# A change to a kernel

A Trainium2 kernel in raw Bass. Each change is traced through the code before it is run; then its result is given, and at the end why.

## The inputs

From the reference program:

~~~python
D_MODEL = 1024
BATCH = 1
SEQ = 512
DEPTH = 1
DEC_BATCH = 8
DEC_SEQ = 8
PAST_LEN = 4096
PAGE_SIZE = 128
N_META = 16
NORM_EPS = 1e-6
CONV_A_DIM = D_MODEL
CONV_A_W = 3
SSD_INNER = 2 * D_MODEL
SSD_HEADDIM = 64
SSD_HEADS = SSD_INNER // SSD_HEADDIM
SSD_STATE = 128
SSD_GROUPS = 4
SSD_HPG = SSD_HEADS // SSD_GROUPS
SSD_CONV_W = 4
SSD_CONV_DIM = SSD_INNER + 2 * SSD_GROUPS * SSD_STATE
SSD_CHUNK = 128
IN_DIM = 3 * CONV_A_DIM + SSD_INNER + SSD_CONV_DIM + SSD_HEADS + 2 * D_MODEL
PEER_HEADS = 8
N_KEYS = 128
N_EXPERTS = N_KEYS * N_KEYS
PEER_TOPK = 16
PEER_QDIM = 256
PEER_HALF = PEER_QDIM // 2
PEER_BLOCK = 256
kernel_name = 'hybrid_shortconv_ssd_peer_step'
_drawn_inputs = setup_inputs
def setup_inputs(seed: int = 0) -> dict:
    key = jax.random.key(seed)
    ks = jax.random.split(key, 32)
    f32 = jnp.float32
    nrm = lambda k, shape, scale: jax.random.normal(k, shape, f32) * scale
    dt_init = jnp.exp(jax.random.uniform(ks[10], (DEPTH, SSD_HEADS), f32, math.log(1e-3), math.log(1e-1)))
    return {
        'x_prompt': nrm(ks[0], (BATCH, SEQ, D_MODEL), 1.0),
        'x_sample': nrm(ks[1], (DEC_BATCH, DEC_SEQ, D_MODEL), 1.0),
        'state_conv_a': nrm(ks[2], (DEPTH, DEC_BATCH, CONV_A_W - 1, CONV_A_DIM), 1.0),
        'state_conv_ssd': nrm(ks[3], (DEPTH, DEC_BATCH, SSD_CONV_W - 1, SSD_CONV_DIM), 1.0),
        'state_ssm': nrm(ks[4], (DEPTH, DEC_BATCH, SSD_HEADS, SSD_HEADDIM, SSD_STATE), 0.1),
        'meta_tokens': nrm(ks[5], (N_META, D_MODEL), 1.0),
        'norm_mix_w': 1.0 + nrm(ks[6], (DEPTH, D_MODEL), 0.02),
        'w_in': nrm(ks[7], (DEPTH, D_MODEL, IN_DIM), D_MODEL ** -0.5),
        'conv_a_w': nrm(ks[8], (DEPTH, CONV_A_W, CONV_A_DIM), CONV_A_W ** -0.5),
        'w_a_out': nrm(ks[9], (DEPTH, CONV_A_DIM, D_MODEL), CONV_A_DIM ** -0.5),
        'ssd_conv_w': nrm(ks[11], (DEPTH, SSD_CONV_W, SSD_CONV_DIM), SSD_CONV_W ** -0.5),
        'ssd_conv_b': nrm(ks[12], (DEPTH, SSD_CONV_DIM), 0.01),
        'ssd_dt_bias': dt_init + jnp.log(-jnp.expm1(-dt_init)),
        'ssd_a_log': jnp.log(jax.random.uniform(ks[13], (DEPTH, SSD_HEADS), f32, 1.0, 16.0)),
        'ssd_d': 1.0 + nrm(ks[14], (DEPTH, SSD_HEADS), 0.1),
        'ssd_norm_w': 1.0 + nrm(ks[15], (DEPTH, SSD_INNER), 0.02),
        'w_ssd_out': nrm(ks[16], (DEPTH, SSD_INNER, D_MODEL), SSD_INNER ** -0.5),
        'w_o': nrm(ks[17], (DEPTH, D_MODEL, D_MODEL), D_MODEL ** -0.5),
        'norm_ffn_w': 1.0 + nrm(ks[18], (DEPTH, D_MODEL), 0.02),
        'peer_w_q': nrm(ks[19], (DEPTH, D_MODEL, PEER_HEADS * PEER_QDIM), D_MODEL ** -0.5),
        'peer_sub_keys': nrm(ks[20], (DEPTH, PEER_HEADS, 2, N_KEYS, PEER_HALF), PEER_HALF ** -0.5),
        'peer_u': nrm(ks[21], (DEPTH, N_EXPERTS, D_MODEL), D_MODEL ** -0.5),
        'peer_v': nrm(ks[22], (DEPTH, N_EXPERTS, D_MODEL), PEER_HEADS ** -0.5),
        'norm_final_w': 1.0 + nrm(ks[23], (D_MODEL,), 0.02),
    }
def setup_inputs(seed=0):
    import zlib
    import numpy as np
    out = dict(_drawn_inputs(seed))
    spreads = {}
    factors = {'ssd_conv_b': 3.666, 'ssd_norm_w': 8.775, 'norm_final_w': 24.361, 'norm_ffn_w': 12.853}
    for name, (base, spread) in spreads.items():
        noise = np.random.default_rng([zlib.crc32(name.encode()), seed]).standard_normal(out[name].shape)
        drawn = base * np.exp(spread * noise) if base else spread * noise
        out[name] = __import__('jax').numpy.asarray(drawn.astype(out[name].dtype))
    for name, factor in factors.items():
        out[name] = (out[name] * factor).astype(out[name].dtype)
    return out
~~~

## The kernel

This version passes the check below. Parts that the changes do not touch are left out, as marked.

~~~python
from contextlib import ExitStack
import concourse.bass as bass
from concourse import mybir
ALU = mybir.AluOpType
ACT = mybir.ActivationFunctionType
AX = mybir.AxisListType
F32 = mybir.dt.float32
F32R = mybir.dt.float32r
BF16 = mybir.dt.bfloat16
F16 = mybir.dt.float16
U32 = mybir.dt.uint32
P = 128
D = 1024
KT = D // P
N_META, SEQ = 16, 512
# ... lines 16 to 18 left out
T = TP + TS
HF = T // 2
HP = TP - HF
TK = T - N_META
HK = TK // 2
EPS = 1e-6
HEADS, HEADDIM, STATE = 32, 64, 128
GROUPS, HPG = 4, 8
GW = HPG * HEADDIM
XT = 2 * D // P
CT = XT + 2 * GROUPS
HA, HS = 2, 3
C0 = N_META - 2 * HA
HC = (T - C0) // 2
LA = HA + TP + DEC_B * (HA + DEC_L)
LS = HS + TP + DEC_B * (HS + DEC_L)
CHUNKS = [(0, N_META)] + [(N_META + P * c, P) for c in range(SEQ // P)] + [(TP, TS)]
NC = len(CHUNKS)
# ... lines 37 to 42 stand in the diff
T_ROWS, T_HALF = TK - P, TK - P - HALF
TT = [(T_ROWS, PH)] + [(t, PH) for t in range(0, T_HALF, P)] + [(T_HALF, PH // 2)]
assert T_HALF % P == 0 and T_HALF <= ND
TB = 16
TW_ = TB // 2
NB = ND // TB
SB = 2 * TB
GI = 8
NG = NKEYS // GI
LOWEST = -3.0e38
# ... lines 53 to 59 stand in the diff
UB = [(b + 1) * (TAIL - 1 - M_LEAD) // NB - b * (TAIL - 1 - M_LEAD) // NB for b in range(NB)]
M_BLOCK = [M_LEAD + sum(UB[:b]) for b in range(NB + 1)]
M_GATE = M_BLOCK[-1]
# ... lines 63 to 65 left out
assert sum(UG_FIRST) == UG
UG_ALL = 9
M_RING = M_TILE[3] + 9
PICK_LAG = 4
ROW_LAG = 3
N_PICK = PH * TOPK
N_ROW = N_PICK + N_PICK // SPREAD
DOTS_T = [0, 26, 26, 26, 12]
# ... lines 74 to 82 left out
RECTS = [(0, 1, 16), (1, 4, 8), (4, 8, 4), (8, TOPK, 2)]
PLACES = [sum((b - a) * w for a, b, w in RECTS[:r]) for r in range(len(RECTS) + 1)]
N_CAND = PLACES[-1]
assert all((i + 1) * (w + 1) > TOPK for a, b, w in RECTS for i in range(a, b))
assert all(w == TOPK >> r and PLACES[r] % w == 0 for r, (a, b, w) in enumerate(RECTS))
SEARCH = 6 * 2 * PH * (NKEYS + 192) + 6 * PH * (N_CAND + 192) + 1400 + 2 * 6400
N_DT, N_XBC, N_A, N_Z, N_GB, N_GA, N_AO, N_SO, N_WO, N_WQ = 1, CT, 3 * KT, XT, KT, KT, KT, 2 * KT, KT, 2 * KT
# ... lines 90 to 94 left out
Q_RAW = 4
XR = -(-T // P)
# ... lines 97 to 125 left out
    after = DOTS_U + DOTS_V
    d0 = N_PICK + sum(after[:u + 1])
    return range(d0, d0 + after[u + 1])
def sums_of(i):
    return range(max(i - I_SUM, 0) * N_ROW // (NKEYS - I_SUM), max(i - I_SUM + 1, 0) * N_ROW // (NKEYS - I_SUM))
def rows_in_order():
    use = [(k, M_TILE[j] + (i + 1) * UT[j] // (n + 1))
           for j, n in enumerate(DOTS_T) for i, k in enumerate(range(sum(DOTS_T[:j]), sum(DOTS_T[:j + 1])))]
    use += [(k, M_BLOCK[b] + UB[b]) for b in range(NB) for k in dots_of(b)]
    use += [(k, TAIL + (k - N_PICK) * 2 * GI // (N_ROW - N_PICK)) for k in range(N_PICK, N_ROW)]
# ... lines 136 to 142 stand in the diff
def slot_of(j):
    if j < J_RING:
        return j % UG
# ... lines 146 to 158 left out
def trunk(nc, xT, x_rows, units, keys, cols, heads, hist_a, hist_s, ssm_in, rows_u, rows_v,
# ... lines 160 to 165 left out
    with ExitStack() as ctx:
        def at(name, off, shape, dt=F32):
# ... lines 168 to 172 left out
        def sem(name):
            return ctx.enter_context(nc.semaphore(name))
# ... lines 175 to 193 left out
        iota = const("iota", [P, P])
# ... lines 195 to 205 left out
        R_HT = pos[0]
        R_RING = R_HT + 2 * KT * TW
        R_XS = R_RING + (RAW + 4) * 4 * D
# ... lines 209 to 246 left out
        rows = [at(f"rows{i}", R1 + i * 4 * D, [P, D]) for i in range(XR - 1)]
# ... lines 248 to 268 left out
        qu = at("qu", R_MA, [P, Q_RAW, TK])
        sgb = at("sgb", R_X, [P, KT, TK])
        n_hi = at("n_hi", R_XS, [P, XT, T], F32R)
        zb = [at(f"zb{i}", R_X + 4 * i * TW, [P, 4, TK]) for i in range(2)]
        n_lo = at("n_lo", R_HT, [P, XT, T], F32R)
        sqg = [at(f"sqg{i}", R_HT + (XT - 2 + i) * TW, [P, TK]) for i in range(2)]
        mt = [at(f"mt{i}", R_TMP + i * TW, [P, TK]) for i in range(2)]
        q = at("q", R_XS, [P, 2 * PH, TK])
# ... lines 277 to 296 stand in the diff
        assert max(tpos[0], R1 + 2 * GI * ND * 4) <= R_UG and R_UG + 5 * 4 * D <= R_X
        late, lpos = stack(A_HIST)
        e_hi0 = late("e_hi0", [P, D], F32R)
        dots = late("dots", [P, N_ROW])
        eid = late("eid", [P, N_ROW], U32)
        coef = at("coef", R_HT + 2 * KT * 4 * TK, [P, N_ROW])
        pick0 = at("pick0", R_XS + 2 * KT * 4 * TK, [P, N_ROW])
        assert 8 * KT * TK + 4 * N_ROW <= 2 * KT * TW
# ... lines 305 to 330 left out
        ps = ctx.enter_context(nc.psum_tensor("ps", [P, 8, 512], F32))
# ... lines 332 to 356 left out
        s_unit = sem("unit_used")
# ... lines 358 to 369 left out
        s_qs = sem("queries_scaled")
# ... lines 371 to 384 left out
        s_h = sem("normed_split")
# ... lines 386 to 427 left out
        s_q = sem("queries_ready")
        s_key = sem("keys_loaded")
        s_sc = sem("scores_ready")
        s_scs = sem("scores_copied")
        s_be = sem("softmax_shifted")
        s_bx = sem("softmax_exp")
        s_pk = sem("picks_ready")
        s_pkT = sem("picks_turned")
# ... lines 436 to 445 left out
        s_scf = sem("scores_read")
        s_ehi = sem("expert_weights_hi")
        s_gp = sem("sample_columns_ready")
        s_hr = sem("sample_rows_ready")
        s_eid = sem("expert_ids_ready")
# ... lines 451 to 491 left out
        def _(sp_):
            sp_.dma_start(col[:], cols).then_inc(s_col, 16)
# ... lines 494 to 497 left out
            for i in range(XR):
                sp_.dma_start(rows[i][:], x_rows[:, i]).then_inc(s_xt[i], 16)
            sp_.dma_start(raw[:, 2, :], units[2]).then_inc(ld[2], 16)
            sp_.dma_start(hd[:, 0:2], heads).then_inc(s_in, 16)
# ... lines 502 to 531 left out
        def _(pool):
            chain = [0]
            def link(ins):
                chain[0] += 1
                ins.then_inc(s_pc, 1)
                pool.wait_ge(s_pc, chain[0])
# ... lines 538 to 557 left out
            def split_unit(r, s, landed, used, hi_done):
# ... lines 559 to 561 left out
                pool.sem_inc(s_wbeg, 1)
# ... lines 563 to 571 left out
            for n in range(U_PEER // RAW * RAW, U_PEER):
                split_unit(n % RAW, n % 2, 16 * (n // RAW + 1), n - 1, n + 1)
            def gather(j):
# ... lines 575 to 584 stand in the diff
                    in_offset=bass.IndirectOffsetOnAxis(ap=eid[:, k:k + 1], axis=0)).then_inc(s_ug[SLOT[j]], 16)
            for m in range(2 * NKEYS):
                n = U_PEER + m
                pool.wait_ge(s_ehi, m + 1)
# ... lines 589 to 596 stand in the diff
        def _(pe):
            mm = pe.matmul
            def unit(n, L, mov_hi, mov_lo, k0=0, start=True, stop=True, slot=None, par=None,
# ... lines 600 to 604 left out
                t0 = 0 if all_tokens or mov_hi.shape[2] == TK else N_META
                if n is not None and n in PARKED[N_PRE:N_A]:
                    a, w_, t0 = accc[par], HC, C0
# ... lines 608 to 679 left out
            for n in range(N_RAW, U_PARK + 1):
# ... lines 681 to 687 left out
                if 0 <= c < NC:
                    t0, w = CHUNKS[c]
# ... lines 690 to 697 left out
            for c, (t0, n) in enumerate(CHUNKS):
                sample = c == NC - 1
                for g in range(GROUPS):
# ... lines 701 to 705 left out
                    if ys < 0:
# ... lines 707 to 717 left out
                        mm(S3, bT[0:n, :], xde[0:n, :], start=True, stop=True).then_inc(s_st, 1)
# ... lines 719 to 765 left out
                    if not sample:
                        mm(S3, bT[0:n, :], xde[0:n, :], start=True, stop=True).then_inc(s_st, 1)
# ... lines 768 to 815 left out
            for k in range(KT):
                if k == 6:
                    added_squares(1 + GROUPS)
                elif k == 7:
# ... lines 820 to 822 left out
            part(U_WQ + 1, 0, 4, gu, L + 1)
            spread_out(1 + GROUPS)
            part(U_WQ + 1, 4, KT, gu, L + 1)
# ... lines 826 to 835 stand in the diff
                pe.wait_ge(s_w, U_PEER + 1 + m)
                pe.wait_ge(s_accf[par], half)
                hi, lo = e_hi[c], w_lo[:, (U_PEER + c) % 2, :]
                for k in range(KT):
                    if parts:
                        pe.wait_ge(parts, k + 1)
                    for i, (w, x_) in enumerate(((hi, mov[0]), (hi, mov[1]), (lo, mov[0]))):
                        last = mm(accp[par], w[:, k * P:(k + 1) * P], x_[:, k, t0:t0 + ND],
# ... lines 844 to 847 left out
            def scores(j):
                t0, heads = TT[j]
                for i in range(2 * PH):
                    r, p0, n = i, 0, P
                    if heads < PH:
                        r, p0, n = i % (2 * heads), i // (2 * heads) * HALF, HALF
                    last = mm(ps[p0:p0 + n, 4 + r // 4, r % 4 * P:(r % 4 + 1) * P], q[:, i, t0:t0 + n],
                              key_sb[:, i, :], start=True, stop=True)
                last.then_inc(s_sc, 1)
            def turn_rows(i, columns, out):
                pe.wait_ge(s_gp, i + 1)
                for k in range(KT):
# ... lines 860 to 866 stand in the diff
                    for p_ in parts:
                        n = p_.stop - p_.start
                        to = (1, 0, 2)[i] * P
# ... lines 870 to 882 stand in the diff
                    activations(m)
            def gates(b, par, first):
                pe.wait_ge(s_oh, b + 1)
# ... lines 886 to 939 left out
        def _(act):
            chain = [0]
            def link(ins):
                chain[0] += 1
                ins.then_inc(s_ac, 1)
                act.wait_ge(s_ac, chain[0])
# ... lines 946 to 961 left out
            def hi_parts(r, out, ks=(0, KT)):
                for k in range(*ks):
                    act.wait_ge(s_hf, r * KT + k + 1)
                    act.activation(halves(out[:, k, :]), normed_rows(r, k, out.shape[2]), ACT.Copy).then_inc(s_hhi, 1)
            def unscaled_hi(w, k, out):
                act.activation(out[:, k, :], x[:, k, T - out.shape[2]:], ACT.Copy, scale=c_(w, k)).then_inc(s_uhi, 1)
# ... lines 968 to 991 left out
            for i in range(XR):
                act.wait_ge(s_xt[i], 16)
                act.activation(rows[i][:], rows[i][:], ACT.Square, accum_out=ss0[:, i:i + 1]).then_inc(s_us, 1)
            act.wait_ge(s_unit, 1)
            act.activation(halves(sp[0][:]), acc[0][0:HEADS], ACT.Copy).then_inc(s_accf[0], 1)
# ... lines 997 to 1011 left out
            act.activation(pk[2], pk[1], ACT.Exp, scale=-1.0).then_inc(s_spe, 1)
            act.activation(hd[:, 2:3], hd[:, 1:2], ACT.Exp).then_inc(s_spe, 1)
# ... lines 1014 to 1022 left out
            for j in range(CT + 1):
                if j < CT:
# ... lines 1025 to 1033 left out
                    act.activation(ps_[2][1], ps_[2][0], ACT.Copy).then_inc(s_accf[n % 2], 1)
# ... lines 1035 to 1037 left out
                if j == 0:
                    act.wait_ge(s_sp, 1)
                    act.activation(dq[64:96, :], dq[0:32, :], ACT.Exp).then_inc(s_de, 1)
                    first, rest = to_end(0, T_END), to_end(T_END, T - T_END)
                    act.activation(first, first, ACT.Exp)
                    act.activation(rest, rest, ACT.Exp).then_inc(s_de, 1)
# ... lines 1044 to 1054 left out
                if 0 <= c < NC:
# ... lines 1056 to 1059 left out
                    act.activation(dqT[0:w, c, :], S0[0:w, 0:P], ACT.Copy).then_inc(s_dTs, 1)
# ... lines 1061 to 1077 left out
            for c, (t0, n) in enumerate(CHUNKS):
                sample = c == NC - 1
                for g in range(GROUPS):
# ... lines 1081 to 1088 left out
                    act.activation(seg[0:n, :, 0:n], seg[0:n, :, 0:n], ACT.Exp, scale=-1.0).then_inc(s_exp, 1)
# ... lines 1090 to 1140 left out
            for i in range(KT):
                act.wait_ge(s_vf, i + 1)
                act.activation(kept(v_hi[:, i, :]), kept(v_f), ACT.Copy).then_inc(s_vhi, 1)
# ... lines 1144 to 1170 left out
            for g in range(GROUPS):
                for j in range(4 * g, 4 * g + 4):
                    act.wait_ge(s_nf, j + 1)
                    act.activation(kept(n_hi[:, j, :]), hf[j % 2][:, 0:TK], ACT.Copy).then_inc(s_nhi, 1)
# ... lines 1175 to 1178 left out
            for j in range(KT):
                act.wait_ge(s_mf, j + 1)
                act.activation(m_hi[:, j, :], ma[:, j, :], ACT.Copy).then_inc(s_mhi, 1)
# ... lines 1182 to 1186 left out
            def query_copy(j, out):
                L = U_WQ - L_SHIFT + j
                act.wait_ge(s_unit, U_WQ + j + 1)
                return act.activation(halves(out), acck[L % 2], ACT.Copy)
            def unscaled_query(j):
# ... lines 1192 to 1197 stand in the diff
            unscaled_query(1)
            hi_parts(1, g_hi, (2, 6))
# ... lines 1200 to 1217 stand in the diff
                if j >= N_WQ - HS_:
                    expert_hi(j - (N_WQ - HS_))
            L0 = U_PEER - L_SHIFT
# ... lines 1221 to 1232 left out
                    .then_inc(s_as[b], 16)
            def activated(m):
                gelu(m, m // 2, m % 2, m < 2)
# ... lines 1236 to 1244 stand in the diff
                act.wait_ge(s_pkT, j)
                n = min(P, ND - TT[j][0])
                here = slice(TT[j][0], TT[j][0] + n)
                blocks = slice(TT[j][0] // TB, (TT[j][0] + n) // TB)
                turned_picks = S0[:, 0:3 * P].rearrange("p (a t) -> p a t", a=3)[:, :, 0:n]
                act.activation(keyb[:, blocks].rearrange("p b i t -> p i b t"),
                               turned_picks[:, 0:2].rearrange("p i (b t) -> p i b t", t=TB), ACT.Copy)
# ... lines 1252 to 1268 stand in the diff
                B, part_ = b // 2, b % 2
                act.wait_ge(s_gm, b + 1)
                if B >= 2 and part_ == 0:
                    act.wait_ge(s_gs[pair_half(B)], 16 * GQ * (B // 2))
                act.activation(gt[:, pair_half(B), :, part_ * TB:(part_ + 1) * TB],
                               ps[:, 4:8, :].rearrange("p a (t i) -> p i (a t)", i=P),
                               ACT.Copy, scale=1.0 / PART).then_inc(s_gt, 1)
# ... lines 1276 to 1292 left out
            act.wait_ge(s_hr, 2)
# ... lines 1294 to 1300 left out
            def act_part(g, u, first=False):
# ... lines 1302 to 1307 left out
                act.activation(prod[u % 2], abuf[:, u // 4, u % 4, :], ACT.Copy).then_inc(s_ap, 1)
            def hi_part(g, u, par):
                act.wait_ge(s_pm, g * GI + u + 1)
                act.activation(p_hi[par][:, u, :], prod[u % 2], ACT.Copy).then_inc(s_phi, 1)
            for u in range(GI):
                gelu(TAIL + u, (TAIL + u) // 2, u % 2)
                if u == 0:
                    act.wait_ge(s_gt, NB)
                    for hb in range(2):
                        act.activation(gbuf[:, hb, NB // 2 - 1], gt[:, 1, hb * (GI // 2):(hb + 1) * (GI // 2), :],
                                       ACT.Copy).then_inc(s_gc, 1)
                expert_hi(TAIL + u + HS_)
                if u == 3:
                    act.wait_ge(s_ud, N_PICK)
# ... lines 1322 to 1355 left out
            act.activation(dots[:], dots[:], ACT.Gelu).then_inc(s_act, 1)
# ... lines 1357 to 1362 left out
            act.activation(osb[:].rearrange("p (a t) -> p a t", a=2), acc_rows, ACT.Copy).then_inc(s_osb, 1)
# ... lines 1364 to 1381 left out
        def _(dve):
            chain = [0]
            def link(ins):
                chain[0] += 1
                ins.then_inc(s_dc, 1)
                dve.wait_ge(s_dc, chain[0])
            tt_, ts_, stt = dve.tensor_tensor, dve.tensor_scalar, dve.scalar_tensor_tensor
# ... lines 1389 to 1400 left out
            def rsqrt(r, scale):
# ... lines 1402 to 1404 left out
                ts_(v, turned[0:nq], scale, EPS, ALU.mult, ALU.add).then_inc(s_vt, 1)
                inverse_root(r, v, i, w)
                diagonals(nq, NT, i).then_inc(s_diag, 1)
            def normed(r, w, out_lo, out_hi, beside=None):
                n = out_lo.shape[2]
                for k in range(KT + 1):
                    if k < KT:
                        if k >= 2:
                            dve.wait_ge(s_h, r * KT + k - 1)
                        stt(normed_rows(r, k, n), halves(x[:, k, T - n:]), c_(w, k), inv[:, :, 0:n // 2],
                            ALU.mult, ALU.mult).then_inc(s_hf, 1)
                    if k:
# ... lines 1417 to 1419 left out
                        tt_(halves(out_lo[:, i, :]), normed_rows(r, i, n), halves(out_hi[:, i, :].bitcast(F32)),
                            ALU.subtract).then_inc(s_h, 1)
# ... lines 1422 to 1434 left out
            ts_(v, ss0, 1.0 / D, EPS, ALU.mult, ALU.add).then_inc(s_vt, 1)
# ... lines 1436 to 1483 left out
            tt_(sample_view(to_end(TP, TS)), cs[:, :, DEC_L - 1:DEC_L].to_broadcast([HEADS, DEC_B, DEC_L]), cs,
                ALU.subtract).then_inc(s_sp, 1)
            def decay_tables():
# ... lines 1487 to 1498 left out
                dve.sem_inc(s_ds, 1)
# ... lines 1500 to 1514 left out
            def head_rows(s):
                t0, n = CHUNKS[s // GROUPS]
                h0 = s % GROUPS * HPG
# ... lines 1518 to 1524 left out
            for c, (t0, n) in enumerate(CHUNKS):
                sample = c == NC - 1
                mask = smask[:].rearrange("p b r -> p (b r)") if sample else causal[0:n, 0:n]
                for g in range(GROUPS):
# ... lines 1529 to 1561 left out
                    tt_(wT[0:n, :, 0:n], seg[0:n, :, 0:n],
                        cbm[0:n, 0:n].unsqueeze(1).to_broadcast([n, HPG, n]), ALU.mult).then_inc(s_wT, 1)
# ... lines 1564 to 1566 left out
                    if sample:
# ... lines 1568 to 1570 left out
                        tt_(ysb[0:n, :], ysb[0:n, :], S1[0:n, :], ALU.add).then_inc(s_ysb, 1)
# ... lines 1572 to 1578 left out
                    else:
# ... lines 1580 to 1586 left out
                        tt_(xg, xg, S2.rearrange("p (j q) -> p j q", j=4), ALU.add).then_inc(s_y2, 1)
# ... lines 1588 to 1591 left out
                        tt_(st, st, S3, ALU.add).then_inc(s_state, 1)
                    if sample:
# ... lines 1594 to 1598 left out
                        for q_ in range(4):
                            pq = prev[:, (2 * g + q_ // 2) % 3, q_ % 2::2, :]
                            dve.wait_ge(s_sst, 4 * g + q_ + 1)
                            tt_(pq, pq, pair_banks[q_ % 2], ALU.add).then_inc(s_snew, 1)
                        dve.wait_ge(s_snew, 4 * (g + 1))
                        dve.sem_inc(s_state, 1)
            dve.wait_ge(s_y2, (NC - 1) * GROUPS)
            def v_low(i):
                dve.wait_ge(s_vhi, i + 1)
                tt_(kept(v_lo[:, i, :]), kept(v_f), kept(v_hi[:, i, :]).bitcast(F32), ALU.subtract).then_inc(s_v, 1)
# ... lines 1609 to 1611 left out
            for i in range(KT):
# ... lines 1613 to 1616 left out
                C, X, B = (cxb[cxb_of(i)][:, a, :] for a in range(3))
                dve.wait_ge(s_cxb[cxb_of(i)], 16 * ((i + 1) // 2) if i else 16)
                tt_(line_a[:, W0:HA + TP], C[:, C0:TP], X[:, C0:TP], ALU.mult)
                tt_(sample_view(line_a[:, HA + TP:])[:, :, HA:], sample_view(C[:, TP:]),
                    sample_view(X[:, TP:]), ALU.mult).then_inc(s_la, 1)
# ... lines 1622 to 1644 left out
            def group_add(g, j):
# ... lines 1646 to 1649 left out
                tt_(a, a, ssp[:, :, 0:HK], ALU.add).then_inc(s_sga, 1)
# ... lines 1651 to 1665 left out
            for g in range(GROUPS):
                dve.wait_ge(s_inv, 2 + g)
                for j in range(4 * g, 4 * g + 5):
# ... lines 1669 to 1675 left out
                    if j > 4 * g:
                        i = j - 1
                        dve.wait_ge(s_nhi, i + 1)
                        tt_(kept(n_lo[:, i, :]), hf[i % 2][:, 0:TK], kept(n_hi[:, i, :]).bitcast(F32),
                            ALU.subtract).then_inc(s_n, 1)
# ... lines 1681 to 1683 left out
            for j in range(KT):
# ... lines 1685 to 1689 left out
                dve.sem_inc(s_accf[L % 2], 1)
                tt_(ma[:, j, :], ma[:, j, :], mt[j % 2][:], ALU.add).then_inc(s_mf, 1)
                dve.wait_ge(s_mhi, j + 1)
                tt_(m_lo[:, j, :], ma[:, j, :], m_hi[:, j, :].bitcast(F32), ALU.subtract).then_inc(s_m, 1)
            dve.wait_ge(s_xr, 16)
            def add_squares(r, k):
                dve.wait_ge(s_sq, XT + KT * (r - GROUPS - 1) + k + 1)
                if k == 1:
                    tt_(sqa[:, 0:TK], squares_of(XT), squares_of(XT + 1), ALU.add).then_inc(s_sqa, 1)
                else:
                    dve.wait_ge(s_sqa, (KT - 2) * (r - GROUPS - 1) + k - 1)
                    tt_(sqa[:, 0:TK], sqa[:, 0:TK], squares_of(XT + k), ALU.add).then_inc(s_sqa, 1)
            for j in range(KT):
# ... lines 1703 to 1706 left out
                dve.sem_inc(s_accf[L % 2], 1)
                dve.sem_inc(s_x1, 1)
# ... lines 1709 to 1714 left out
            dve.wait_ge(s_inv, 2 + GROUPS)
            normed(1, "ffn", g_lo, g_hi)
            dve.wait_ge(s_unit, U_WQ + Q_RAW)
# ... lines 1718 to 1724 stand in the diff
            tt_(g_sum[:], *sample_cols, ALU.add).then_inc(s_gp, 1)
            dve.wait_ge(s_out, 48)
            def top16(vals, idx, src, rows, cols, step):
                for i in range(rows):
                    last = dve.max(vals[:, i, 0:8], src[:, i, :])
                    step(cols)
                link(last)
                for i in range(rows):
                    dve.max_index(idx[:, i, 0:8], vals[:, i, 0:8], src[:, i, :])
                    last = dve.match_replace(src[:, i, :], vals[:, i, 0:8], src[:, i, :], LOWEST)
                    step(3 * cols)
                link(last)
                for i in range(rows):
                    last = dve.max(vals[:, i, 8:16], src[:, i, :])
                    step(cols)
                link(last)
                for i in range(rows):
                    last = dve.max_index(idx[:, i, 8:16], vals[:, i, 8:16], src[:, i, :])
                    step(cols)
                link(last)
# ... lines 1745 to 1748 left out
            def row_dot(k):
                rows = row_landed(k)
                dve.tensor_tensor_reduce(rows, rows, h_rows if k < N_PICK else h_spread, 1.0, 0.0, ALU.mult, ALU.add, dots[:, k:k + 1])\
                    .then_inc(s_ud, 1)
            def row_sum(k):
                rows = row_landed(N_ROW + k)
                a = acc_rows if k < N_PICK else acc_spread
                if k % N_PICK:
                    dve.wait_ge(s_ud, PLACE[N_ROW + k])
                    stt(a, rows, coef[:, k:k + 1], a, ALU.mult, ALU.add).then_inc(s_ud, 1)
                else:
                    ts_(a, rows, coef[:, k:k + 1], None, ALU.mult).then_inc(s_ud, 1)
            def one_hots(b, par, due=()):
                if b >= 2:
                    dve.wait_ge(s_gm, b - 1)
                shape = [P, 2, TW_, P, 2]
                across = iota2[:].unsqueeze(1).to_broadcast([P, 2 * TW_, P, 2])
                keys_ = keyb[:, b].rearrange("p i (a c) -> p (i a) c", c=2).unsqueeze(2)\
# ... lines 1767 to 1769 left out
                tt_(oh[:, par, 1:3].rearrange("p i a k c -> p (i a) k c"), across, keys_, ALU.is_equal).then_inc(s_eq, 1)
                for k in due[0:1]:
                    row_dot(k)
                dve.wait_ge(s_eq, b + 1)
                tt_(oh[:, par, 0:2], plain, weights, ALU.mult).then_inc(s_oh, 1)
                for k in due[1:]:
                    row_dot(k)
            def parted_weights(j):
                dve.wait_ge(s_pks, j)
                here = slice(TT[j][0], min(TT[j][0] + P, ND))
# ... lines 1780 to 1798 stand in the diff
                               pair[:, :, 0, a:b].unsqueeze(3).to_broadcast(rect),
                               pair[:, :, 1, 0:w].unsqueeze(2).to_broadcast(rect), ALU.add)
                link(last)
                step(1400 * heads // 8)
                top16(best, besti[:].rearrange("p (h k) -> p h k", h=PH), cand, heads, N_CAND + 192, step)
# ... lines 1804 to 1814 stand in the diff
                link(ts_(lev, place, PLACES[1], None, ALU.is_ge))
                link(stt(lev, place, PLACES[2], lev, ALU.is_ge, ALU.add))
                link(stt(lev, place, PLACES[3], lev, ALU.is_ge, ALU.add))
                link(tt_(lev, widest[:].to_broadcast([P, np_]), lev, ALU.logical_shift_right))
                link(tt_(colm, place, lev, ALU.bitwise_and))
# ... lines 1820 to 1852 stand in the diff
                        own0, pick_0 = i * NX // HALF * HALF + HALF - NX, i * NX % HALF
                        own, here = slice(own0, own0 + NX), slice(pick_0, pick_0 + N_ROW - N_PICK)
                        dve.tensor_copy(pick0[to, N_PICK:], pick[own, 2, here])
                        last = stt(coef[to, N_PICK:], pick[own, 0, here], float(NKEYS), pick[own, 1, here],
                                   ALU.mult, ALU.add)
                    link(last)
                    dve.tensor_copy(eid[:, N_PICK:], coef[:, N_PICK:]).then_inc(s_eid, 1)
                    spread_cols = (a[:, :, ND:T_ROWS].bitcast(F32).unsqueeze(2).to_broadcast([P, KT, SPREAD, NX])
                                   for a in (g_hi, g_lo))
                    tt_(g_spread[:], *spread_cols, ALU.add).then_inc(s_gp, 1)
# ... lines 1863 to 1874 left out
            dve.wait_ge(s_hr, 2)
# ... lines 1876 to 1879 left out
            def add_tile(g, u):
                p_ = (L0 + u) % 2
                dve.wait_ge(s_unit, g * KT + (U_PEER + NKEYS + u + 1))
                xu = x[:, u, N_META:N_META + ND]
                tt_(xu, xu, accp[p_], ALU.add).then_inc(s_x2, 1)
                dve.wait_ge(s_x2, g * KT + u + 1)
                dve.sem_inc(s_accf[p_], 1)
# ... lines 1887 to 1934 left out
            for u in range(KT):
                if u == 2:
                    dve.wait_ge(s_ot, 1)
                    for xk, turned_out in ((x[:, :, T - P:], turned_rows), (x[:, :, T - NS:T - P], turned_spread)):
                        tt_(xk, xk, turned_out, ALU.add).then_inc(s_xs, 1)
# ... lines 1940 to 1950 left out
def inputs_of(x_prompt, x_sample, state_conv_a, state_conv_ssd, state_ssm, meta_tokens, norm_mix_w, w_in,
# ... lines 1952 to 1954 left out
    A = lambda a: np.asarray(a)
# ... lines 1956 to 1981 left out
    keys = np.ascontiguousarray(A(peer_sub_keys)[0].transpose(3, 0, 1, 2).reshape(P, 2 * PH, NKEYS))
    colp = lambda a: A(a).reshape(-1, P).T
    cols = np.ascontiguousarray(np.concatenate([
# ... lines 1985 to 1988 left out
    heads = np.ascontiguousarray(np.tile(np.stack([A(ssd_dt_bias)[0], A(ssd_a_log)[0]], 1), (P // HEADS, 1)))
# ... lines 1990 to 2021 left out
~~~

## The check

Each version is built for the chip and then run in the instruction-level simulator with its race detector on. The run must end, and the outputs must be finite and agree with the reference within bounds. A version can fail by a data race, a semaphore race, a deadlock, NaN or inf, wrong values, a read of memory that it has not written, or a refusal by the build. The simulator fills memory that was never written with NaN and refuses most reads of bytes that still belong to an earlier tile.

## Change 1, to the kernel above

~~~diff
--- before.py
+++ after.py
@@ -37,6 +37,8 @@
 PH, NKEYS, TOPK = 8, 128, 16
 HALF = P // 2
 SPREAD = 4
+PAIR = 2
+PARTS = PH // PAIR
 NX = P // SPREAD
 NS = P + NX
 ND = TK - NS
@@ -53,7 +55,7 @@
 NT = 8
 NQ = T // NT
 TAIL = NKEYS - GI
-UT = [12, 18, 19, 19, 9]
+UT = [4, 20, 20, 20, 10]
 M_TILE = [sum(UT[:j]) for j in range(len(UT) + 1)]
 M_TOP = M_TILE[-1]
 M_LEAD = M_TOP + 2
@@ -136,7 +138,7 @@
     return use + [(N_ROW + k, TAIL + i) for i in range(I_SUM, NKEYS) for k in sums_of(i)]
 ROWS = rows_in_order()
 PLACE = {k: j for j, (k, _) in enumerate(ROWS)}
-M_FIRST = UT[0] + 1
+M_FIRST = 2
 def used_until(j):
     return max(ROWS[j][1] + ROW_LAG, M_FIRST + len(UG_FIRST))
 J_RING = UG + sum(used_until(j) < M_RING for j in range(N_ROW))
@@ -277,20 +279,19 @@
         tk, tpos = stack(R1)
         sc = tk("sc", [P, 2 * PH, NKEYS])
         cand = at("cand", tpos[0], [P, PH, N_CAND])
-        eq = tk("eq", [P, PH, TOPK * TOPK], BF16)
+        eq = tk("eq", [P, 2 * PH, TOPK * TOPK], BF16)
         key_sb = tk("key_sb", [P, 2 * PH, NKEYS])
         top = tk("top", [P, 2 * PH, TOPK])
         topi = tk("topi", [P, 2 * PH, TOPK], U32)
         topf = tk("topf", [P, 2 * PH, TOPK], BF16)
-        keyd = tk("keyd", [P, PH, TOPK], BF16)
+        keyd = tk("keyd", [P, 2 * PH, TOPK], BF16)
         best = tk("best", [P, PH, TOPK])
         besti = tk("besti", [P, PH * TOPK], U32)
         level = tk("level", [P, PH * TOPK], U32)
         widest = tk("widest", [P, 1], U32)
         column = tk("column", [P, PH * TOPK], U32)
         bself = tk("bself", [P, 2, PH * TOPK], BF16)
-        steps = tk("steps", [P, TOPK], BF16)
-        starts = tk("starts", [P, TOPK], BF16)
+        marks = tk("marks", [P, 2, TOPK], BF16)
         sm = tk("sm", [P, 2, PH])
         pick = tk("pick", [P, 3, PH * TOPK])
         R_UG = R1 + 2 * 4 * NKEYS * SB
@@ -575,10 +576,12 @@
                 if row_before(j) is not None:
                     pool.wait_ge(s_ud, row_before(j) + 1)
                 elif j == J_RING:
-                    pool.wait_ge(s_sc, len(TT))
+                    pool.wait_ge(s_sc, PARTS - 1 + len(TT))
                 k = ROWS[j][0]
-                if k == N_PICK:
-                    pool.wait_ge(s_eid, 2)
+                if k < N_PICK and k % (PAIR * TOPK) == 0:
+                    pool.wait_ge(s_eid, k // (PAIR * TOPK) + 1)
+                elif k == N_PICK:
+                    pool.wait_ge(s_eid, PARTS + 1)
                 table, k = (rows_u, k) if k < N_ROW else (rows_v, k - N_ROW)
                 pool.indirect_dma_start(
                     out=ug[SLOT[j]][:], out_offset=None, in_=table,
@@ -589,8 +592,8 @@
                 pool.wait_ge(s_unit, n - 1)
                 pool.tensor_tensor(w_lo[:, n % 2, :], raw[:, n % RAW, :], e_hi[m % HS_].bitcast(F32), ALU.subtract)\
                     .then_inc(s_w, 1)
-                if m == UT[0] + 1:
-                    pool.wait_ge(s_eid, 1)
+                if m == M_FIRST:
+                    pool.wait_ge(s_hr, 1)
                 for j in gathers_after(m):
                     gather(j)
         @block.tensor
@@ -826,10 +829,20 @@
             for j in range(2, Q_RAW):
                 tile(U_WQ + j, L + j, *gu)
             as_ready(U_WQ + Q_RAW, L + Q_RAW, (g_hi, g_lo), s_h, KT)
+            def first_scores(c):
+                if c == 0:
+                    pe.wait_ge(s_key, 16)
+                    pe.wait_ge(s_qs, Q_RAW)
+                else:
+                    pe.wait_ge(s_q, 4 * c + 4 - Q_RAW)
+                for i in range(4 * c, 4 * c + 4):
+                    last = mm(ps[:, 4 + c, i % 4 * P:(i % 4 + 1) * P], q[:, i, T_ROWS:TK], key_sb[:, i, :],
+                              start=True, stop=True)
+                last.then_inc(s_sc, 1)
             for j in range(Q_RAW + 1, N_WQ):
+                if j % 4 == 1:
+                    first_scores(j // 4 - 1)
                 tile(U_WQ + j, L + j, g_hi, g_lo)
-            pe.wait_ge(s_q, N_WQ)
-            pe.wait_ge(s_key, 16)
             L0 = U_PEER - L_SHIFT
             def expert_unit(m, c, half, mov, t0, parts=None):
                 par = (L0 + c) % 2
@@ -860,7 +873,7 @@
                     last = pe.transpose(out[:, k // 4, k % 4 * P:(k % 4 + 1) * P], columns[:, k], ident[:])
                 last.then_inc(s_hr, 1)
             def picks(j):
-                pe.wait_ge(s_scs, min(j + 2, len(TT)))
+                pe.wait_ge(s_scs, PARTS - 1 + min(j + 2, len(TT)))
                 pe.wait_ge(s_pk, j + 1)
                 parts = [slice(0, P)] if TT[j][1] == PH else [slice(0, HALF), slice(HALF, P)]
                 for i in range(3):
@@ -870,13 +883,13 @@
                         last = mm(S0[p_, to:to + n], pick[p_, i, 0:n], ident[p_, p_], start=True, stop=True)
                 last.then_inc(s_pkT, 1)
             turn_rows(0, g_sum[:], h_rows)
-            scores(0)
+            first_scores(PARTS - 1)
             for j in range(len(TT)):
                 for m in range(M_TILE[j], M_TILE[j + 1]):
                     if m == M_TILE[j] + PICK_LAG and j > 1:
                         picks(j - 1)
-                    if m == M_TILE[j] + PICK_LAG + 2 and j + 1 < len(TT):
-                        pe.wait_ge(s_scs, j + 1)
+                    if m == M_TILE[j] + (PICK_LAG + 2 if j else 2) and j + 1 < len(TT):
+                        pe.wait_ge(s_scs, PARTS + j)
                         if j > 1:
                             pe.wait_ge(s_pks, j - 1)
                         scores(j + 1)
@@ -1192,6 +1205,7 @@
                 query_copy(j, qu[:, j, :]).then_inc(s_qu, 1)
                 act.wait_ge(s_qu, j + 1)
                 act.sem_inc(s_accf[(U_WQ - L_SHIFT + j) % 2], 1)
+            act.dma_start(key_sb[:], keys).then_inc(s_key, 16)
             deviation(1 + GROUPS)
             unscaled_query(0)
             hi_parts(1, g_hi, (0, 2))
@@ -1200,18 +1214,27 @@
             unscaled_query(2)
             hi_parts(1, g_hi, (6, KT))
             unscaled_query(3)
-            act.wait_ge(s_h, 2 * KT)
-            act.dma_start(key_sb[:], keys).then_inc(s_key, 16)
             def expert_hi(m, i=None, quads=1):
                 n = U_PEER + m
                 step = 0 if i is None else i * (4 * quads)
                 act.wait_ge(ld[n % RAW], 16 * (n // RAW + 1) + (step * 4 if i is not None else 0))
                 act.wait_ge(s_unit, n - HS_ + 1 + step)
                 act.activation(e_hi[m % HS_], raw[:, n % RAW, :], ACT.Copy).then_inc(s_ehi, 1)
+            def first_scores_out(c):
+                act.wait_ge(s_sc, c + 1)
+                act.activation(sc[:, 4 * c:4 * c + 4].rearrange("p a k -> p (a k)"), ps[:, 4 + c, :],
+                               ACT.Copy).then_inc(s_scs, 1)
+            def first_exp(c):
+                act.wait_ge(s_be, c + 1)
+                act.activation(best[:, 0:PAIR], best[:, 0:PAIR], ACT.Exp).then_inc(s_bx, 1)
             for j in range(Q_RAW, N_WQ):
                 link(query_copy(j, q[:, j, :]))
                 act.sem_inc(s_accf[(U_WQ - L_SHIFT + j) % 2], 1)
                 act.sem_inc(s_q, 1)
+                if j % 4 == 0:
+                    first_scores_out(j // 4 - 1)
+                elif j % 4 == 2:
+                    first_exp(j // 4 - 1)
                 if j == N_WQ - HS_:
                     act.wait_ge(s_out, 48)
                     act.wait_ge(s_qs, Q_RAW)
@@ -1236,9 +1259,8 @@
                 expert_hi(m + HS_)
             def scores_out(j):
                 nb = TT[j][1] // 2
-                act.wait_ge(s_sc, j + 1)
-                if j:
-                    act.wait_ge(s_scf, j)
+                act.wait_ge(s_sc, PARTS + j)
+                act.wait_ge(s_scf, j)
                 act.activation(sc[:, 0:4 * nb].rearrange("p (a b) k -> p a (b k)", a=nb), ps[:, 4:4 + nb, :],
                                ACT.Copy).then_inc(s_scs, 1)
             def picks_out(j):
@@ -1252,17 +1274,19 @@
                 act.activation(partb[:, blocks, 0], turned_picks[:, 2].rearrange("p (b t) -> p b t", t=TB),
                                ACT.Copy, scale=PART)
                 act.activation(wrest[:, here], turned_picks[:, 2], ACT.Copy, scale=PART).then_inc(s_pks, 1)
-            scores_out(0)
+            first_scores_out(PARTS - 1)
             for j in range(len(TT)):
                 m0, n = M_TILE[j], UT[j]
                 heads = TT[j][1]
                 for m in range(m0, m0 + n):
                     if m == m0 + PICK_LAG and j > 1:
                         picks_out(j - 1)
-                    if m == m0 + n // 2 + 2 and j + 1 < len(TT):
+                    if j == 0 and m == n - 1:
+                        first_exp(PARTS - 1)
+                    if m == m0 + (n // 2 + 2 if j else n - 1) and j + 1 < len(TT):
                         scores_out(j + 1)
-                    if m == m0 + 3 * n // 4 + 1:
-                        act.wait_ge(s_be, j + 1)
+                    if j and m == m0 + 3 * n // 4 + 1:
+                        act.wait_ge(s_be, PARTS + j)
                         act.activation(best[:, 0:heads], best[:, 0:heads], ACT.Exp).then_inc(s_bx, 1)
                     activated(m)
             def gates_out(b):
@@ -1718,7 +1742,6 @@
             for j in range(Q_RAW):
                 dve.wait_ge(s_qu, j + 1)
                 link(tt_(halves(q[:, j, :]), halves(qu[:, j, :]), inv[:, :, 0:HK], ALU.mult))
-                dve.sem_inc(s_q, 1)
                 dve.sem_inc(s_qs, 1)
             sample_cols = (g_hi[:, :, T_ROWS:].bitcast(F32), g_lo[:, :, T_ROWS:].bitcast(F32))
             dve.wait_ge(s_h, 2 * KT)
@@ -1780,19 +1803,14 @@
                 blocks = slice(here.start // TB, here.stop // TB)
                 rest = wrest[:, here].rearrange("p (b t) -> p b t", t=TB)
                 link(tt_(partb[:, blocks, 1], rest, partb[:, blocks, 0], ALU.subtract))
-            for j, (t0, heads) in enumerate(TT):
+            def search(scored, h0, heads, step):
                 rows, np_ = 2 * heads, heads * TOPK
-                due = [*range(sum(DOTS_T[:j]), sum(DOTS_T[:j + 1]))]
-                passed = [0]
-                def step(cols):
-                    passed[0] += cols * 8 // heads
-                    if due and passed[0] * (DOTS_T[j] + 1) >= SEARCH * (DOTS_T[j] - len(due) + 1):
-                        row_dot(due.pop(0))
-                dve.wait_ge(s_scs, j + 1)
-                top16(top, topi, sc, rows, NKEYS + 192, step)
-                dve.sem_inc(s_scf, 1)
+                picked = slice(h0 * TOPK, h0 * TOPK + np_)
+                dve.wait_ge(s_scs, scored)
+                top16(top, topi, sc[:, 2 * h0:], rows, NKEYS + 192, step)
+                if h0 + heads == PH or heads == PH // 2:
+                    dve.sem_inc(s_scf, 1)
                 pair = top[:, 0:rows].rearrange("p (h i) k -> p h i k", i=2)
-                shape = [P, heads, TOPK, TOPK]
                 for r, (a, b, w) in enumerate(RECTS):
                     rect = [P, heads, b - a, w]
                     last = tt_(cand[:, 0:heads, PLACES[r]:PLACES[r + 1]].rearrange("p h (i j) -> p h i j", j=w),
@@ -1804,11 +1822,11 @@
                 link(dve.tensor_reduce(sm[:, 0, 0:heads], best[:, 0:heads, 0:1], AX.X, ALU.max))
                 tt_(best[:, 0:heads], best[:, 0:heads], sm[:, 0, 0:heads].unsqueeze(2).to_broadcast([P, heads, TOPK]),
                     ALU.subtract).then_inc(s_be, 1)
-                if j == 0:
-                    dve.tensor_copy(steps[:], iota[:, 0:TOPK])
-                    dve.memset(starts[:, 0:1], 0.0)
+                if scored == 1:
+                    dve.tensor_copy(marks[:, 1], iota[:, 0:TOPK])
+                    dve.memset(marks[:, 0, 0:1], 0.0)
                     for r, (a, b, w) in enumerate(RECTS[1:]):
-                        ts_(starts[:, a:b], iota[:, a:b], float(w), float(PLACES[r + 1] - a * w), ALU.mult, ALU.add)
+                        ts_(marks[:, 0, a:b], iota[:, a:b], float(w), float(PLACES[r + 1] - a * w), ALU.mult, ALU.add)
                     ts_(widest[:], iota_i[:, 0:1], 0, TOPK - 1, ALU.mult, ALU.add)
                     dve.tensor_copy(iota2[:], iota[:].unsqueeze(2).to_broadcast([P, P, 2]))
                 place, lev, colm = (a[:, 0:np_] for a in (besti, level, column))
@@ -1820,33 +1838,45 @@
                 dve.tensor_reduce(bself[:, 0, 0:np_], place.unsqueeze(2), AX.X, ALU.max)
                 dve.tensor_reduce(bself[:, 1, 0:np_], colm.unsqueeze(2), AX.X, ALU.max)
                 link(dve.tensor_copy(topf[:, 0:rows], topi[:, 0:rows]))
-                keyf = topf[:, 0:rows].rearrange("p (h i) k -> p h i k", i=2)
-                dve.tensor_copy(keyd[:, 0:heads, 0:1], keyf[:, :, 0, 0:1])
-                link(tt_(keyd[:, 0:heads, 1:], keyf[:, :, 0, 1:], keyf[:, :, 0, 0:TOPK - 1], ALU.subtract))
+                keyf = topf[:, 0:rows].rearrange("p (h i) k -> p i h k", i=2)
+                keys_ = keyd[:, 0:rows].rearrange("p (i h) k -> p i h k", i=2)
+                dve.tensor_copy(keys_[:, :, :, 0:1], keyf[:, :, :, 0:1])
+                link(tt_(keys_[:, :, :, 1:], keyf[:, :, :, 1:], keyf[:, :, :, 0:TOPK - 1], ALU.subtract))
+                met = eq[:, 0:rows].rearrange("p (i h) (k j) -> p i (h k) j", i=2, j=TOPK)
+                shape = [P, 2, np_, TOPK]
+                link(tt_(met, bself[:, :, 0:np_].unsqueeze(3).to_broadcast(shape),
+                         marks[:].unsqueeze(2).to_broadcast(shape), ALU.is_ge))
+                weighed = eq[:, 0:rows].rearrange("p r (k j) -> p r k j", j=TOPK)
+                link(tt_(weighed, weighed, keyd[:, 0:rows].unsqueeze(2).to_broadcast([P, rows, TOPK, TOPK]), ALU.mult))
+                step(8192 * heads // 8)
+                link(dve.tensor_reduce(pick[:, 0:2, picked], met, AX.X, ALU.add))
+                step(4608 * heads // 8)
+                dve.wait_ge(s_bx, scored)
+                link(dve.tensor_reduce(sm[:, 0, 0:heads], best[:, 0:heads], AX.X, ALU.add))
+                link(dve.reciprocal(sm[:, 1, 0:heads], sm[:, 0, 0:heads]))
+                link(tt_(pick[:, 2, picked].rearrange("p (h k) -> p h k", h=heads), best[:, 0:heads],
+                         sm[:, 1, 0:heads].unsqueeze(2).to_broadcast([P, heads, TOPK]), ALU.mult))
+            for c in range(PARTS):
+                search(c + 1, c * PAIR, PAIR, lambda cols: None)
+                here = slice(c * PAIR * TOPK, (c + 1) * PAIR * TOPK)
+                dve.tensor_copy(pick0[:, here], pick[:, 2, here])
+                link(stt(dots[:, here], pick[:, 0, here], float(NKEYS), pick[:, 1, here], ALU.mult, ALU.add))
+                dve.tensor_copy(eid[:, here], dots[:, here]).then_inc(s_eid, 1)
+            dve.sem_inc(s_pk, 1)
+            dve.wait_ge(s_hr, 1)
+            dve.wait_ge(s_eid, PARTS)
+            for j, (t0, heads) in enumerate(TT[1:], 1):
+                np_ = heads * TOPK
+                due = [*range(sum(DOTS_T[:j]), sum(DOTS_T[:j + 1]))]
+                passed = [0]
+                def step(cols):
+                    passed[0] += cols * 8 // heads
+                    if due and passed[0] * (DOTS_T[j] + 1) >= SEARCH * (DOTS_T[j] - len(due) + 1):
+                        row_dot(due.pop(0))
                 if j > 1:
                     dve.wait_ge(s_pkT, j - 1)
-                e3 = eq[:, 0:heads].rearrange("p h (k j) -> p (h k) j", j=TOPK)
-                e4 = eq[:, 0:heads].rearrange("p h (k j) -> p h k j", j=TOPK)
-                look = ((starts, ALU.is_ge, keyd[:, 0:heads]), (steps, ALU.is_equal, keyf[:, :, 1, :]))
-                for i, (marks, meets, key) in enumerate(look):
-                    link(tt_(e3, bself[:, i, 0:np_].unsqueeze(2).to_broadcast([P, np_, TOPK]),
-                             marks[:].unsqueeze(1).to_broadcast([P, np_, TOPK]), meets))
-                    link(tt_(e4, e4, key.unsqueeze(2).to_broadcast(shape), ALU.mult))
-                    step(4096 * heads // 8)
-                    link(dve.tensor_reduce(pick[:, i, 0:np_], e3, AX.X, ALU.add))
-                    step(2304 * heads // 8)
-                dve.wait_ge(s_bx, j + 1)
-                link(dve.tensor_reduce(sm[:, 0, 0:heads], best[:, 0:heads], AX.X, ALU.add))
-                link(dve.reciprocal(sm[:, 1, 0:heads], sm[:, 0, 0:heads]))
-                link(tt_(pick[:, 2, 0:np_].rearrange("p (h k) -> p h k", h=heads), best[:, 0:heads],
-                         sm[:, 1, 0:heads].unsqueeze(2).to_broadcast([P, heads, TOPK]), ALU.mult))
+                search(PARTS + j, 0, heads, step)
                 dve.sem_inc(s_pk, 1)
-                if j == 0:
-                    dve.tensor_copy(pick0[:, 0:np_], pick[:, 2, 0:np_])
-                    link(stt(coef[:, 0:np_], pick[:, 0, 0:np_], float(NKEYS), pick[:, 1, 0:np_], ALU.mult, ALU.add))
-                    dve.tensor_copy(eid[:, 0:np_], coef[:, 0:np_]).then_inc(s_eid, 1)
-                    dve.wait_ge(s_hr, 1)
-                    dve.wait_ge(s_eid, 1)
                 if heads < PH:
                     for i in range(SPREAD):
                         to = slice(i * NX, (i + 1) * NX)
~~~

### Trace

1. Hunks in diff order.
 - Constants `PAIR = 2`, `PARTS = 4`. `UT` becomes [4,20,20,20,10], sum still 74 against 77−3 = 74 before (12+18+19+19+9 = 77, so the sum falls by 3; corrected in step 2). `M_FIRST = 2`.
 - SBUF stack from R1: `eq` and `keyd` double, and `marks` replaces `steps` and `starts`.
 - Pool gathers: new `s_sc`, `s_eid` and `s_hr` waits.
 - PE: `first_scores` into banks 4+c inside the query loop. `pe.wait_ge(s_q, N_WQ)` and the `s_key` wait leave their old place, and `picks`/`scores` thresholds shift.
 - ACT: the key DMA moves earlier without the `s_h` wait. `first_scores_out` and `first_exp` are added, with new thresholds.
 - DVE: the `s_q` increment is dropped. `search` handles two heads at a time for the first token tile, and ids go through `dots` instead of `coef`.

2. `UT` sums: old 12+18+19+19+9 = 77, new 4+20+20+20+10 = 74. `M_TOP` and everything after it derive from this sum, so no printed constant contradicts it. `M_TILE` = 0,4,24,44,64,74.

3. Space, in bytes per partition from R1. `sc`, `eq` and `key_sb` take 8192 each (24576). `top` and `topi` take 2048, `topf` and `keyd` 1024. `best`, `besti`, `level`, `column` and `bself` take 2560; `widest` 4; `marks` 64; `sm` 64; `pick` 1536. The total is 31876. `R_UG` is R1 + 2*4*128*32 = R1 + 32768, so the assert holds barring large padding. `cand` (8*72*4 = 2304) lies over the start of `eq`; both are used by DVE alone, in sequence. This closes.

4. Semaphore counts. `s_q` now rises 12 times, all from ACT for j = 4..15. `first_scores(c)` waits for 4c: c=1 needs queries 4..7 (4), c=2 needs 8..11 (8), c=3 needs 12..15 (12). Queries 0..3 are covered by `s_qs` at 4. `s_sc` and `s_scs` reach 4 over the parts, then 4+j, matching `PARTS + j`. The ring's `PARTS - 1 + len(TT)` = 8 is the last scores. `s_scf` rises when `h0 + heads == PH` (c=3) and once per later tile, the four-head one included, so `scores_out(j)` at `s_scf >= j` is met.

5. Can the query loop deadlock? At ACT j=4, `first_scores_out(0)` waits `s_sc >= 1`; PE issues that before tile 5 after `s_qs` 4, which needs none of queries 4 to 15. At ACT j=6, `first_exp(0)` needs DVE's first search up to its `s_be` increment, and that part needs only `s_scs` 1 and `s_out` 48. At j=8 and j=12 PE's `first_scores(1)` and `(2)` precede tiles 9 and 13 and need `s_q` 4 and 8, already raised at j=7 and j=11. In tile 0, `first_exp(3)` at m=3 needs `s_scs` 4, given before the loop. No cycle is visible, though the place of the `s_out` DMAs is left out.

6. Is DVE's early `dve.wait_ge(s_pkT, j - 1)` a cycle? For j=2, PE's `picks(1)` runs at m = 24+4 and waits `s_scs >= 3+3 = 6`, which is `scores_out(2)`. That needs `s_scf` 2, raised in search 1, and `s_pk` 2, raised after search 1. Both precede DVE's wait. It closes.

7. Arithmetic of `search`. `keyd` now holds key differences for both axes in (i h) order, and `eq` rows follow the same order through `met`. With `is_ge` against `marks`, the products telescope to the chosen key; all are integers under 128, exact in bf16. Patterns have three free dimensions, as `rect` already had. `marks` is written at `scored == 1` before the first use, with links between.

8. `dots[:, here]` as scratch: each `row_dot(k)` writes its column later in DVE order, after `dve.wait_ge(s_eid, PARTS)`. The gathers wait `k // 32 + 1` for k = 0, 32, 64, 96, then 5 at `N_PICK`; the increments are four plus one. Consistent.

9. Key DMA: `act.wait_ge(s_h, 2 * KT)` no longer precedes it, and `key_sb` moves to R1+16384. What last occupied those bytes is in left-out lines; this stays open.

10. The removed PE wait. `pe.wait_ge(s_q, N_WQ)` stood before `turn_rows(0, g_sum[:], h_rows)`. What covers that call now? `turn_rows` holds only `pe.wait_ge(s_gp, i + 1)`, then the transposes. `s_gp` 1 comes from DVE's `tt_(g_sum[:], ...)`, which follows `s_h` 2*KT and the four raw queries, not queries 14 and 15. `first_scores(PARTS - 1)`, with its `s_q` 12, is issued after `turn_rows(0, ...)`.

11. Do the banks meet? `h_rows` is a transpose output, so PSUM, indexed `out[:, k // 4, k % 4 * P...]`: two whole banks. DVE's `row_dot` still reads it while `scores(j)` writes all of banks 4 to 7, so it lies in banks 0 to 3. The query accumulators `acck[0]` and `acck[1]` hold 576 fp32 columns each. The Trainium skill's PSUM page gives 512 per bank, so each takes two banks, four in all. They are in use while `first_scores` fills banks 4, 5 and 6, whose results must survive, so they lie in four of 0, 1, 2, 3 and 7. At most one of banks 0 to 3 is then free, while `h_rows` needs two. At least one bank is shared.

12. Follow the last trips. Tile 15 reuses the accumulator of 13, so ACT's copy of 13 is known complete by the accumulator-free protocol. The copies of 14 and 15, `query_copy(j, q[:, j, :])` reading `acck[L % 2]`, are ordered before nothing PE has waited on. ACT's copy of 15 starts only after `s_unit` for tile 15, and it also sits behind `first_exp(2)` at j=14. PE passes straight from tile 15 to the transposes. If the shared bank belongs to 15, the transposes overwrite it before or during the copy; if to 14, the copy is merely unordered. The PSUM page calls a TensorE write with another engine's access in one bank and quadrant a collision.

13. Weighing. The counts, space and arithmetic hold; the key DMA is undecided. The lost order between `query_copy` for the last queries and the writes of `h_rows` follows from printed lines, and no printed wait replaces `s_q >= N_WQ`. The race detector is expected to report a PSUM conflict between PE's transposes and ACT's copy before any wrong output is compared.

Verdict before the run: it fails with a data race (chance of passing: 11 in 100).

### Result

The version failed with a data race.

~~~text
PsumBankConflict: PSUM bank conflict (core 0): PE WRITE(ps) and the earlier Activation READ(ps) both use PSUM bank 2, partitions 0-31, and nothing orders them: the earlier instruction is Activation instruction #530 and engine PE is only synchronized with Activation instructions through #528.
Prior Instruction I-16359 : ACT Activation wait:S[unit_used]>=128 out=[dt.float32@q_141_set+8064:[[9216, 128], [1, 576]]] in=[dt.float32@ps_set+1024:[[4096, 128], [512, 2], [1, 288]], 0, 1, 0] func=ActivationFunctionType.Copy  update:S[scalar_chain]++1
Current Instruction I-9966 :  PE Matmult wait:S[sample_columns_ready]>=1 out=[dt.float32@ps_set+1024:[[4096, 128], [1, 128]]] in=[dt.float32@ident_49_set:[[128, 128], [1, 128]], dt.float32@g_sum_180_set:[[1024, 128], [1, 128]]] start_tensor_calc=True stop_tensor_calc=True is_transpose=True tile_size=(128, 128) tile_position=(0, 0) 
~~~

## Trying a fix

Step 12 holds in its branch for query 14: output offset 8064 is 14 × 576, and `ps` offset 1024 is bank 2, where `h_rows` starts. PE knows Activation through #528, not copy #530. `s_q` at 12 before `turn_rows(0, ...)` covers both last copies.

~~~diff
--- before.py
+++ after.py
@@ -883,4 +883,5 @@
                         last = mm(S0[p_, to:to + n], pick[p_, i, 0:n], ident[p_, p_], start=True, stop=True)
                 last.then_inc(s_pkT, 1)
+            pe.wait_ge(s_q, N_WQ - Q_RAW)
             turn_rows(0, g_sum[:], h_rows)
             first_scores(PARTS - 1)
~~~

ACT raises `s_q` only after `link` has waited for each copy, so 12 orders the copies of queries 14 and 15 before the transposes. ACT reaches 12 through `first_exp(2)`, which needs scores already issued by PE and no `s_hr`, so no cycle follows. `first_scores(PARTS - 1)` already waits for the same count. The remaining risk is a later fault hidden so far, in the gathers that now start at unit 2 or in slots set by left-out lines. Chance of passing: 82 in 100.

The patched version passed the check.

The pass confirms that ordering the late `query_copy` reads before `turn_rows(0, ...)` is enough for this check; the patched version was not run on a chip. It cures the fault and keeps the partial waits. A count of 11 would cover query 14; 12 also makes the transposes wait for query 15's copy, though `first_scores(PARTS - 1)` needs that count directly afterwards. The hidden fault feared in the gathers did not show.

## Why change 1 failed

The rule is that one engine may write a PSUM bank in a 32-partition quadrant only after another engine's earlier read there has finished. Before the change `pe.wait_ge(s_q, N_WQ)` ensured that, because each ACT step of `s_q` follows `link(query_copy(...))`. `s_gp` says nothing of the late copies. A chip is exposed too: the Trainium skill's PSUM page says a TensorE write at the same time as a ScalarE read in one bank and quadrant raises `PSUM_COLLISION`, and the read mostly returns wrong data.

The trace in hindsight. The verdict was right, and for the real cause. Step 10 decided it by asking what covered `turn_rows` after the removed wait; step 11 deduced a shared bank without seeing the accumulator addresses. Step 1's "sum still 74" is false, since the old `UT` sums to 77; step 2 already corrects it. The result settles step 12's either/or for query 14, whose copy was unordered. Step 9's doubt about the early key DMA rested on left-out lines; the patched version leaves that DMA where it is and passes, which answers it for the simulator only. Step 5 left the place of the `s_out` DMAs open; the same pass covers that.

To carry over. When a change splits one wait for all results into partial waits, check each instruction between the old place and the last new wait for what it still needed from the old one. Here PSUM transposes that reuse an accumulator's banks needed the copy out of them to be complete.
